# Moving more of the start-up adaLN column products from VectorE to TensorE: the per-chunk split of the shared weight ring, its counts and its unit loops

A Trainium2 kernel in raw Bass, reviewed for correctness before it was run.

## The reference

~~~python
import math
import jax, jax.numpy as jnp
from jax import lax
import numpy as np
D_MODEL = 2048
BATCH = 1
SEQ = 256
DEPTH = 2
N_MIXERS = 2
N_S5 = (DEPTH + 1) // 2
N_DSA = DEPTH // 2
S5_GROUP = 16
S5_GROUPS = D_MODEL // S5_GROUP
S5_STATE = 64
DT_MIN = 0.001
DT_MAX = 0.1
N_HEADS = 16
HEAD_DIM = D_MODEL // N_HEADS
IDX_HEADS = 16
IDX_DIM = 64
TOPK_MAX = 256
Q_BLOCK = 128
ROPE_THETA = 10000.0
DSA_IN = 3 * D_MODEL + IDX_HEADS * IDX_DIM + IDX_HEADS + IDX_DIM
D_FF = ((8 * D_MODEL // 3 + 255) // 256) * 256
ALPHA = (2.0 * DEPTH) ** 0.25
BETA = (8.0 * DEPTH) ** -0.25
LN_EPS = 1e-5
kernel_name = "hybrid_s5_dsa_deepnorm_adaln"
def layer_norm(x, g, b):
    xf = x.astype(jnp.float32)
    mu = jnp.mean(xf, axis=-1, keepdims=True)
    var = jnp.mean(jnp.square(xf - mu), axis=-1, keepdims=True)
    y = (xf - mu) * lax.rsqrt(var + LN_EPS)
    return (y * g.astype(jnp.float32) + b.astype(jnp.float32)).astype(x.dtype)
def rope_tables(positions, dim):
    inv = 1.0 / (ROPE_THETA ** (jnp.arange(0, dim, 2, dtype=jnp.float32) / dim))
    ang = positions.astype(jnp.float32)[..., None] * inv
    return jnp.cos(ang), jnp.sin(ang)
def apply_rope(x, cos, sin):
    half = x.shape[-1] // 2
    xf = x.astype(jnp.float32)
    x1, x2 = xf[..., :half], xf[..., half:]
    cs, sn = cos[:, :, None, :], sin[:, :, None, :]
    return jnp.concatenate([x1 * cs - x2 * sn, x2 * cs + x1 * sn], axis=-1).astype(x.dtype)
def s5_mixer(h, in_w, a_re, a_im, log_dt, b_re, b_im, c_re, c_im, d_skip, glu_w, glu_b):
    Bsz, L, D = h.shape
    f32 = jnp.float32
    u = h @ in_w
    ug = u.reshape(Bsz, L, S5_GROUPS, S5_GROUP).astype(f32).astype(jnp.complex64)
    lam = lax.complex(a_re.astype(f32), a_im.astype(f32))
    dt = jnp.exp(log_dt.astype(f32))[:, None]
    lam_bar = jnp.exp(lam * dt)
    bmat = lax.complex(b_re.astype(f32), b_im.astype(f32))
    b_bar = ((lam_bar - 1.0) / lam)[..., None] * bmat
    bu = jnp.einsum('gnp,blgp->lbgn', b_bar, ug)
    a_seq = jnp.broadcast_to(lam_bar, (L,) + lam_bar.shape)
    def combine(left, right):
        a_l, b_l = left
        a_r, b_r = right
        return a_r * a_l, a_r[:, None] * b_l + b_r
    _, states = lax.associative_scan(combine, (a_seq, bu), axis=0)
    cmat = lax.complex(c_re.astype(f32), c_im.astype(f32))
    y = jnp.real(jnp.einsum('gpn,lbgn->blgp', cmat, states)).reshape(Bsz, L, D)
    y = y + d_skip.astype(f32) * u.astype(f32)
    g = jax.nn.gelu(y).astype(h.dtype)
    z = g @ glu_w + glu_b
    val, gate = jnp.split(z, 2, axis=-1)
    return val * jax.nn.sigmoid(gate)
def dsa_mixer(h, cos_h, sin_h, cos_i, sin_i, in_w, out_w):
    Bsz, L, D = h.shape
    f32 = jnp.float32
    k_top = min(TOPK_MAX, L // 4)
    proj = h @ in_w
    q, k, v, qi, wi, ki = jnp.split(
        proj, [D, 2 * D, 3 * D, 3 * D + IDX_HEADS * IDX_DIM, 3 * D + IDX_HEADS * IDX_DIM + IDX_HEADS], axis=-1)
    q = apply_rope(q.reshape(Bsz, L, N_HEADS, HEAD_DIM), cos_h, sin_h)
    k = apply_rope(k.reshape(Bsz, L, N_HEADS, HEAD_DIM), cos_h, sin_h)
    v = v.reshape(Bsz, L, N_HEADS, HEAD_DIM)
    qi = apply_rope(qi.reshape(Bsz, L, IDX_HEADS, IDX_DIM), cos_i, sin_i)
    ki = apply_rope(ki[:, :, None, :], cos_i, sin_i)[:, :, 0, :]
    wi = wi * (IDX_HEADS ** -0.5)
    key_pos = jnp.arange(L)
    gather = jax.vmap(lambda arr, idx: arr[idx])
    def block(i):
        start = i * Q_BLOCK
        qb = lax.dynamic_slice_in_dim(q, start, Q_BLOCK, axis=1)
        qib = lax.dynamic_slice_in_dim(qi, start, Q_BLOCK, axis=1)
        wib = lax.dynamic_slice_in_dim(wi, start, Q_BLOCK, axis=1)
        qpos = start + jnp.arange(Q_BLOCK)
        causal = key_pos[None, :] <= qpos[:, None]
        s_idx = jnp.einsum('bqhd,bsd->bqhs', qib, ki, preferred_element_type=f32) * (IDX_DIM ** -0.5)
        score = jnp.einsum('bqh,bqhs->bqs', wib.astype(f32), jax.nn.relu(s_idx))
        score = jnp.where(causal[None], score, -jnp.inf)
        _, sel = lax.top_k(score, k_top)
        valid = sel <= qpos[None, :, None]
        kg = gather(k, sel)
        vg = gather(v, sel)
        logits = jnp.einsum('bqhd,bqkhd->bhqk', qb, kg, preferred_element_type=f32) * (HEAD_DIM ** -0.5)
        logits = jnp.where(valid[:, None], logits, -jnp.inf)
        p = jax.nn.softmax(logits, axis=-1).astype(v.dtype)
        ob = jnp.einsum('bhqk,bqkhd->bqhd', p, vg)
        return ob.reshape(Bsz, Q_BLOCK, D)
    out = lax.map(block, jnp.arange(L // Q_BLOCK))
    out = jnp.transpose(out, (1, 0, 2, 3)).reshape(Bsz, L, D)
    return out @ out_w
def swiglu(h, w_in, w_out):
    g, u = jnp.split(h @ w_in, 2, axis=-1)
    return (jax.nn.silu(g) * u) @ w_out
def setup_inputs(seed: int = 0) -> dict:
    key = jax.random.key(seed)
    ks = jax.random.split(key, 24)
    f32 = jnp.float32
    D = D_MODEL
    def nrm(k, shape, scale):
        return jax.random.normal(k, shape, f32) * scale
    x = nrm(ks[0], (BATCH, SEQ, D), 1.0)
    c = nrm(ks[1], (BATCH, D), 1.0)
    positions = (jax.random.randint(ks[2], (BATCH, 1), 0, 4096) + jnp.arange(SEQ)[None, :]).astype(jnp.int32)
    ada_w = nrm(ks[3], (DEPTH, D, 6 * D), 0.1 * D ** -0.5)
    ada_b = nrm(ks[4], (DEPTH, 6 * D), 0.01)
    ln_g = 1.0 + nrm(ks[5], (DEPTH, 2, D), 0.02)
    ln_b = nrm(ks[6], (DEPTH, 2, D), 0.02)
    s5_in_w = nrm(ks[7], (N_S5, D, D), D ** -0.5)
    n_idx = jnp.arange(S5_STATE, dtype=f32)
    s5_a_re = -0.5 * jnp.exp(nrm(ks[8], (N_S5, S5_GROUPS, S5_STATE), 0.05))
    s5_a_im = math.pi * n_idx + nrm(ks[9], (N_S5, S5_GROUPS, S5_STATE), 0.05)
    s5_log_dt = jax.random.uniform(ks[10], (N_S5, S5_GROUPS), f32, math.log(DT_MIN), math.log(DT_MAX))
    s5_b_re = nrm(ks[11], (N_S5, S5_GROUPS, S5_STATE, S5_GROUP), (2 * S5_GROUP) ** -0.5)
    s5_b_im = nrm(ks[12], (N_S5, S5_GROUPS, S5_STATE, S5_GROUP), (2 * S5_GROUP) ** -0.5)
    s5_c_re = nrm(ks[13], (N_S5, S5_GROUPS, S5_GROUP, S5_STATE), S5_STATE ** -0.5)
    s5_c_im = nrm(ks[14], (N_S5, S5_GROUPS, S5_GROUP, S5_STATE), S5_STATE ** -0.5)
    s5_d = nrm(ks[15], (N_S5, D), 1.0)
    s5_glu_w = nrm(ks[16], (N_S5, D, 2 * D), D ** -0.5)
    s5_glu_w = s5_glu_w.at[:, :, :D].multiply(BETA)
    s5_glu_b = nrm(ks[17], (N_S5, 2 * D), 0.01)
    dsa_in_w = nrm(ks[18], (N_DSA, D, DSA_IN), D ** -0.5)
    dsa_out_w = nrm(ks[19], (N_DSA, D, D), BETA * D ** -0.5)
    ffn_w_in = nrm(ks[20], (DEPTH, D, 2 * D_FF), D ** -0.5)
    ffn_w_out = nrm(ks[21], (DEPTH, D_FF, D), BETA * D_FF ** -0.5)
    return {"x": x, "c": c, "positions": positions, "ada_w": ada_w, "ada_b": ada_b,
            "ln_g": ln_g, "ln_b": ln_b, "s5_in_w": s5_in_w, "s5_a_re": s5_a_re, "s5_a_im": s5_a_im,
            "s5_log_dt": s5_log_dt, "s5_b_re": s5_b_re, "s5_b_im": s5_b_im, "s5_c_re": s5_c_re,
            "s5_c_im": s5_c_im, "s5_d": s5_d, "s5_glu_w": s5_glu_w, "s5_glu_b": s5_glu_b,
            "dsa_in_w": dsa_in_w, "dsa_out_w": dsa_out_w, "ffn_w_in": ffn_w_in, "ffn_w_out": ffn_w_out}
def reference(x, c, positions, ada_w, ada_b, ln_g, ln_b, s5_in_w, s5_a_re, s5_a_im, s5_log_dt,
              s5_b_re, s5_b_im, s5_c_re, s5_c_im, s5_d, s5_glu_w, s5_glu_b, dsa_in_w, dsa_out_w,
              ffn_w_in, ffn_w_out):
    cos_h, sin_h = rope_tables(positions, HEAD_DIM)
    cos_i, sin_i = rope_tables(positions, IDX_DIM)
    c_act = jax.nn.silu(c)
    for i in range(DEPTH):
        mod = c_act @ ada_w[i] + ada_b[i]
        sh1, sc1, g1, sh2, sc2, g2 = [m[:, None, :] for m in jnp.split(mod, 6, axis=-1)]
        h = x * (1.0 + sc1) + sh1
        j = i // N_MIXERS
        if i % N_MIXERS == 0:
            y = s5_mixer(h, s5_in_w[j], s5_a_re[j], s5_a_im[j], s5_log_dt[j], s5_b_re[j], s5_b_im[j],
                         s5_c_re[j], s5_c_im[j], s5_d[j], s5_glu_w[j], s5_glu_b[j])
        else:
            y = dsa_mixer(h, cos_h, sin_h, cos_i, sin_i, dsa_in_w[j], dsa_out_w[j])
        x = layer_norm(ALPHA * x + (1.0 + g1) * y, ln_g[i, 0], ln_b[i, 0])
        h = x * (1.0 + sc2) + sh2
        x = layer_norm(ALPHA * x + (1.0 + g2) * swiglu(h, ffn_w_in[i], ffn_w_out[i]), ln_g[i, 1], ln_b[i, 1])
    return x
_drawn_inputs = setup_inputs
def setup_inputs(seed=0):
    import zlib
    import numpy as np
    out = dict(_drawn_inputs(seed))
    spreads = {}
    factors = {'ada_b': 4.95,
     's5_a_re': 64.0,
     's5_a_im': 36.584,
     's5_log_dt': 37.856,
     's5_b_re': 48.496,
     's5_b_im': 51.208,
     's5_c_re': 49.584,
     's5_c_im': 49.576,
     's5_glu_b': 8.0}
    for name, (base, spread) in spreads.items():
        noise = np.random.default_rng([zlib.crc32(name.encode()), seed]).standard_normal(out[name].shape)
        drawn = base * np.exp(spread * noise) if base else spread * noise
        out[name] = __import__('jax').numpy.asarray(drawn.astype(out[name].dtype))
    for name, factor in factors.items():
        out[name] = (out[name] * factor).astype(out[name].dtype)
    return out
~~~

## The kernel before

This version passed the check below.

Parts that the change does not touch are left out, as marked.

~~~python
from contextlib import ExitStack
import numpy as np
import concourse.bass as bass
from concourse import mybir
F32 = mybir.dt.float32
F32R = mybir.dt.float32r
I32 = mybir.dt.int32
ALU = mybir.AluOpType
ACT = mybir.ActivationFunctionType
AXX = mybir.AxisListType.X
ds = bass.ds
P = 128
SEQ = 256
TOK = SEQ // P
D = 2048
KT = D // P
DEPTH = 2
HEADS = 16
HD = D // HEADS
IDX_HEADS = 16
IDX_DIM = 64
TOPK = min(256, SEQ // 4)
D_FF = 5632
GROUPS = 128
GSIZE = 16
STATE = 64
ALPHA = (2.0 * DEPTH) ** 0.25
LN_EPS = 1e-5
ROPE_THETA = 10000.0
NB = 512
UK = 2
RING = 4
CW = 1024
STAGE = 2 * D // CW
COLS = 2 * STAGE
AW = 512
AU = D // P
LAPS = AU // RING
SHARED = 2
COL_PE = SHARED * LAPS
COL_DVE = STAGE * AU - COL_PE
ARING = 8
G = D // AW
STREAM = [(0, 0, 2 * D, 0, None), (G, 0, 5 * D, 1, None), (2 * G, 1, 2 * D, 0, None),
          (3 * G, 1, 0, None, 4 * KT), (5 * G, 1, 3 * D, None, 6 * KT), (7 * G, 1, 5 * D, 1, None)]
STREAMED = 8 * G
TC = 64
PAIRS = GROUPS // 2
TWO_PI = 6.283185307179586
C1 = 6.28125
C2 = float(np.float32(int((TWO_PI - C1) * 2 ** 21) / 2 ** 21))
C3 = float(np.float32(TWO_PI - C1 - C2))
ROUND = 12582912.0
MASKED = -3.0e38
TAKEN = -3.3e38
UNSEEN = 1.0e30
def shape_constants():
    out = np.zeros((P, 98), np.float32)
    for at, dim in ((0, HD), (HD // 2, IDX_DIM)):
        power = np.arange(0, dim, 2, dtype=np.float32) / np.float32(dim)
        out[:, at:at + dim // 2] = np.float32(1.0) / np.power(np.float32(ROPE_THETA), power).astype(np.float32)
    odd = (np.arange(P) // GSIZE) % 2
    out[:, 96] = 1 - odd
    out[:, 97] = odd
    return out
def build(nc, x, c, positions, ada_w, ada_b, ln_g, ln_b, s5_in_w, s5_a_re, s5_a_im, s5_log_dt, s5_b_re, s5_b_im,
          s5_c_re, s5_c_im, s5_d, s5_glu_w, s5_glu_b, dsa_in_w, dsa_out_w, ffn_w_in, ffn_w_out, consts, out):
    ctx = ExitStack()
    with ctx:
        K = 1024
        MAP = {}
        top = [0]
        def region(name, size):
            MAP[name] = top[0]
            top[0] += size
        for name, size in (("xz", 16 * K), ("hT_hi", 16 * K), ("hT_lo", 16 * K), ("aT_hi", 16 * K), ("aT_lo", 16 * K),
                           ("w_raw", 16 * K), ("w_hi", 16 * K), ("w_lo", 16 * K), ("growA", 8 * K), ("growB", 8 * K),
                           ("ada_raw", 16 * K), ("ada_acc", 4 * K), ("brow", 4 * K), ("lnrow", 8 * K), ("stgA", 4 * K),
                           ("stgB", 4 * K), ("uT", 16 * K), ("ident", 512), ("ones", 512), ("parT", 512),
                           ("sin", 768), ("cos", 768), ("modcol", 768), ("phase", 3 * K), ("small", 768)):
            region(name, size)
        base = (nc.sbuf_base + 31) // 32 * 32
        ctx.enter_context(nc.sbuf_tensor("slab", [P, top[0] // 4], F32))
        def at(name, where, shape, dtype=F32, plus=0):
            return nc.alloc_sbuf_tensor_at(name, shape, dtype, offset=base + MAP[where] + plus)
        xz = at("xz", "xz", [P, TOK, D])
        hT_hi = at("hT_hi", "hT_hi", [P, KT, SEQ], F32R)
        hT_lo = at("hT_lo", "hT_lo", [P, KT, SEQ], F32R)
        aT_hi = at("aT_hi", "aT_hi", [P, KT, SEQ], F32R)
        aT_lo = at("aT_lo", "aT_lo", [P, KT, SEQ], F32R)
        w_raw = at("w_raw", "w_raw", [P, RING, UK, NB])
        w_hi = at("w_hi", "w_hi", [P, RING, UK, NB], F32R)
        w_lo = at("w_lo", "w_lo", [P, RING, UK, NB], F32R)
        grow = at("grow", "growA", [P, 2 * D])
        ada_raw = at("ada_raw", "ada_raw", [P, ARING, AW])
        ada_acc = at("ada_acc", "ada_acc", [P, AW])
        brow = at("brow", "brow", [P, AW])
        col_acc = [at("col_acc0", "ada_acc", [P, CW]), at("col_acc1", "brow", [P, CW])]
        col_row = at("col_row", "w_lo", [P, CW], plus=12 * K)
        col_raw = [at("col_raw0", "ada_raw", [P, RING, CW]), at("col_raw1", "w_raw", [P, RING, CW])]
        lnrow = at("lnrow", "lnrow", [P, 2, 2, NB])
        glub = at("glub", "lnrow", [P, 2, NB])
        stg = [at("stgA", "stgA", [P, TOK, NB]), at("stgB", "stgB", [P, TOK, NB])]
        ident = at("ident", "ident", [P, P])
        ones = at("ones", "ones", [P, P])
        parT = at("parT", "parT", [P, P])
        sin_t = at("sin_t", "sin", [P, 192])
        cos_t = at("cos_t", "cos", [P, 192])
        modcol = at("modcol", "modcol", [P, 4 * DEPTH * KT])
        csil = at("csil", "small", [P, KT])
        dcol = at("dcol", "small", [P, KT], plus=64)
        scol = at("scol", "small", [P, KT], plus=128)
        bcol = at("bcol", "small", [P, KT], plus=192)
        stats = at("stats", "small", [P, TOK, 4, 6], plus=256)
        mv = at("mv", "small", [P, TOK, 2], plus=448)
        rstd = at("rstd", "small", [P, TOK, 2], plus=480)
        wic = at("wic", "small", [P, TOK, IDX_HEADS], plus=512)
        soft = at("soft", "small", [P, 4, 4], plus=640)
        uT = at("uT", "uT", [P, KT, SEQ])
        st = [at("st0", "w_hi", [P, TC, 2, PAIRS]), at("st1", "growB", [P, TC, 2, PAIRS])]
# ... lines 121 to 136 left out
        def pre(name, shape, dtype=F32):
# ... lines 138 to 141 left out
            scratch[0] += (n + 31) // 32 * 32
            return t
        cst = pre("cst", [P, 98])
        parn = pre("parn", [P, P])
# ... lines 146 to 182 left out
        PS = [ctx.enter_context(nc.psum_tensor("psA", [P, TOK, NB], F32)),
              ctx.enter_context(nc.psum_tensor("psB", [P, TOK, NB], F32))]
        T = ctx.enter_context(nc.psum_tensor("psT", [P, 2, NB], F32))
        M = ctx.enter_context(nc.psum_tensor("psM", [P, 2, NB], F32))
        def sem(name):
            return ctx.enter_context(nc.semaphore(name))
# ... lines 189 to 210 left out
            sem("rec"), sem("states_ready"), sem("y_full"), sem("y_ready"), sem("g_ready"), sem("g_hi"), sem("s5_done"))
        idx_full, idx_relu, idx_read, sel_ready = sem("idx_full"), sem("idx_relu"), sem("idx_read"), sem("sel_ready")
        lg_full, lg_ready, exp_done, p_ready, pT_full, pT_ready, o_full, o_hi, o_ready = (
            sem("lg_full"), sem("lg_ready"), sem("exp_done"), sem("p_ready"), sem("pT_full"), sem("pT_ready"),
            sem("o_full"), sem("o_hi"), sem("o_ready"))
        out_ready, out_landed = sem("out_ready"), sem("out_landed")
        class Run:
            def __init__(self, kind, n, w, col, row=0, units=KT // UK, layer=0, part=0, ada=(), before=None):
                self.kind, self.n, self.w, self.row, self.units = kind, n, w, row, units
                self.col = col
                self.step = 2 * NB if col[1] - col[0] == NB else NB
                self.layer, self.part, self.before = layer, part, before
                self.ada = list(ada)
                self.blocks = 1 if kind == "ki" else 2
                self.per = self.blocks * units
                self.width = IDX_HEADS + IDX_DIM if kind == "ki" else NB
        s5_in = Run("u", 2, s5_in_w[0], (0, NB), ada=[(0, 2, 0)], before="x")
        glu = Run("glu", 4, s5_glu_w[0], (D, 0), ada=[(0, 2, 2), (2, 4, 4)], before="s5")
        runs = [s5_in, glu]
        parts = [4, 4, 3]
        for layer in range(DEPTH):
            if layer == 1:
                runs += [Run("rope", 4, dsa_in_w[0], (0, NB), layer=1, ada=[(0, 4, 21)], before="ln"),
                         Run("v", 2, dsa_in_w[0], (2 * D, 2 * D + NB), layer=1, ada=[(0, 2, 25)]),
                         Run("idx", 1, dsa_in_w[0], (3 * D, 3 * D + NB), layer=1, ada=[(0, 1, 27)]),
                         Run("ki", 1, dsa_in_w[0], (3 * D + IDX_HEADS * IDX_DIM, 0), layer=1),
                         Run("z", 2, dsa_out_w[0], (0, NB), layer=1, part=2, before="attention")]
            done = 0
            for part, n in enumerate(parts):
                ada = [[[(0, 2, 6), (2, 4, 8)], [(0, 4, 12)], [(0, 2, 18), (2, 3, 20)]], [[(0, 4, 28)], [], []]][layer][part]
                z_ada = [[[(0, 2, 10)], [(0, 2, 16)], []], [[], [], []]][layer][part]
                runs += [Run("ff", n, ffn_w_in[layer], (done * NB, D_FF + done * NB), layer=layer, part=part, ada=ada,
                             before="ln" if part == 0 else None),
                         Run("z", 2, ffn_w_out[layer], (0, NB), row=done * NB, units=2 * n, layer=layer, part=part,
                             ada=z_ada)]
                done += n
        attn_out_chunks = 7 * G
        assert SEQ // TC == STAGE
        attn_out = next(r for r in runs if r.before == "attention")
        unit = turn = hs = aT_parts = norms = 0
        roped = 1
        use = [0, 0]
        for r in runs:
            r.h0 = hs
            r.norm = norms
            if r.before in ("x", "ln"):
                r.hturn = turn
                turn += 4
                hs += 4
                norms += r.before == "ln"
            r.unit, r.turn, r.use, r.roped, r.aT0 = unit, turn, list(use), roped, aT_parts
            unit += r.per * r.n
            r.turns = {"u": 2, "rope": 2, "idx": 2, "ff": 1, "ki": 1}.get(r.kind, 0)
            turn += r.turns * r.n
            use[0] += r.n
            use[1] += r.n if r.blocks == 2 else 0
            roped += r.n * r.blocks if r.kind in ("rope", "idx", "ki") else 0
            aT_parts += r.n if r.kind == "ff" else 0
        runs[-1].final = True
        UNITS, TURNS, NORMS = unit, turn, norms
        AHEAD = RING - 1
        def iterations(eng, r):
            cuts = sorted({0, 1, r.n} | {a for a, b, q in r.ada} | {b for a, b, q in r.ada})
            for lo, hi in zip(cuts[:-1], cuts[1:]):
                q = next((q + lo - a for a, b, q in r.ada if a <= lo < b), None)
                if hi - lo == 1 or r is runs[0] or r is runs[-1]:
                    for i in range(lo, hi):
                        yield i, (None if q is None else q + i - lo), q
                else:
                    with eng.Fori(lo, hi) as i:
                        yield i, (None if q is None else i + (q - lo)), q
        def streamed(q_first):
            return next(e for e in reversed(STREAM) if e[0] <= q_first)
        def not_gates(q_first):
            return sum(streamed(q)[3] is None for q in range(q_first))
        def ada_at(n, per):
            return [k for k in range(AU) if 1 + k * (per - 5) // AU == n]
        def column_source(m):
            return m // (2 * STAGE), m // STAGE % 2 * 3 * D - m // STAGE * STAGE * CW
        def by_pe(m, k):
            return m < SHARED and k % RING == RING - 1
        def col_before(m, k):
            pe_units = sum(by_pe(n // AU, n % AU) for n in range(m * AU + k))
            return pe_units, m * AU + k - pe_units
        def closing(r, i):
            if not (isinstance(i, int) and i == 0):
                return r, i - 1
            before = runs.index(r) - 1
            return None if r.before or before < 0 else (runs[before], runs[before].n - 1)
        def closes(r):
            return r is runs[-1] or bool(runs[runs.index(r) + 1].before)
        def product(r, i, s):
            return r.unit + i * r.per + (s + 1) * r.units
        def cols(i, s):
            return ds(i * (2 * NB) + s * NB, NB)
        block = ctx.enter_context(nc.Block())
        @block.sync
        def _(sp):
            sp.dma_start(cst[:], consts).then_inc(in_landed, 16)
            sp.dma_start(cdn[0:KT], c.rearrange("b (t p) -> (b t) p", p=P)).then_inc(in_landed, 16)
            sp.dma_start(cdn[KT:2 * KT], s5_d.rearrange("b (t p) -> (b t) p", p=P)).then_inc(in_landed, 16)
            sp.dma_start(parn[0:64], ln_g.rearrange("i j (t p) -> (i j t) p", p=P)).then_inc(in_landed, 16)
            sp.dma_start(parn[64:128], ln_b.rearrange("i j (t p) -> (i j t) p", p=P)).then_inc(in_landed, 16)
            sp.dma_start(a_re[:], s5_a_re[0]).then_inc(in_landed, 16)
            sp.dma_start(a_im[:], s5_a_im[0]).then_inc(in_landed, 16)
            sp.dma_start(ldt[:], s5_log_dt[0].rearrange("(g o) -> g o", o=1)).then_inc(in_landed, 16)
            for row, c0 in ((0, 0), (32, 3 * D)):
                for layer in range(DEPTH):
                    sp.dma_start(biasn[64 * layer + row:64 * layer + row + 32],
                                 ada_b[layer, c0:c0 + 2 * D].rearrange("(a p) -> a p", p=P)).then_inc(bias_landed, 16)
            sp.dma_start(pos_i[:], positions.rearrange("b (a p) -> p (b a)", p=P), allow_slow_non_contiguous=True).then_inc(in_landed, 16)
            def column(first, i, step):
                at_ = first + i * step
                return at_ if isinstance(at_, int) else sp.snap(at_)
            def ada_unit(first, k, layer, col):
                if not (isinstance(first, int) and first + k < ARING):
                    sp.wait_ge(ada_used, first + (k - ARING + 1))
                sp.dma_start(ada_raw[:, k % ARING], ada_w[layer, k * P:(k + 1) * P, ds(col, AW)]
                             ).then_inc(ada_landed[k % ARING], 16)
            def col_unit(ring, k, layer, col):
                sp.dma_start(col_raw[ring][:, k % RING], ada_w[layer, k * P:(k + 1) * P, ds(col, CW)]
                             ).then_inc(col_landed[k % RING], 16)
            def first_col_unit(m, k):
                if m * AU + k >= RING:
                    last = divmod(m * AU + k - RING, AU)
                    if by_pe(*last):
                        sp.wait_ge(col_used, col_before(*last)[0] + 1)
                    else:
                        sp.wait_ge(col_summed, col_before(*last)[1] + 1)
                col_unit(0, k, 0, m * CW)
            def w_unit(r, n, s, k, col):
                row = r.row + k * UK * P
                sp.dma_start(w_raw[:, n % RING, :, 0:r.width],
                             r.w[row:row + UK * P, ds(col, r.width)].rearrange("(k p) n -> p k n", p=P)
                             ).then_inc(w_landed[n % RING], 16)
            for k in range(AU):
                first_col_unit(0, k)
                if k == 3:
                    sp.dma_start(Bnat[0][:], s5_b_re[0]).then_inc(b_landed, 16)
                    sp.dma_start(Bnat[1][:], s5_b_im[0]).then_inc(b_landed, 16)
                if k == 5:
                    for ri, src in ((0, s5_c_re), (1, s5_c_im)):
                        sp.dma_start(Cnat[ri][:], src[0].rearrange("(t g) q n -> (g q) t n", g=8)).then_inc(cm_landed, 16)
            for k in range(AU):
                first_col_unit(1, k)
            sp.dma_start(xz[:], x.rearrange("b (a p) d -> p (b a) d", p=P)).then_inc(x_landed, 16)
            for n in range(RING):
                w_unit(runs[0], n, 0, n, 0)
            for m in range(2, STAGE):
                for k in range(AU):
                    first_col_unit(m, k)
            for r in runs:
                if r is runs[0]:
                    sp.wait_ge(col_used, COL_PE)
                    sp.wait_ge(col_summed, COL_DVE)
                if r is glu:
                    sp.wait_ge(w_lo_ready, glu.unit)
                    layer, c0 = column_source(STAGE)
                    with sp.Fori(STAGE, 2 * STAGE) as m:
                        col, used = column(c0, m, CW), column(COL_PE - STAGE * AU, m, AU)
                        for k in range(AU):
                            sp.wait_ge(col_used, used + (k - RING + 1))
                            col_unit(1, k, layer, col)
                for i, q, q_first in iterations(sp, r):
# ... lines 375 to 380 left out
                    for n in range(r.per):
                        s, k = divmod(n, r.units)
                        first = isinstance(i, int) and i == 0 and n < RING
                        early = r is glu and n == r.units - 1
                        if first and r is glu:
                            sp.wait_ge(col_used, COL_PE + STAGE * AU + (n - RING + 1))
                        elif not (first and r is runs[0]) and not (r is glu and n == r.units):
                            sp.wait_ge(w_lo_ready, u + (n - RING + 1 + early))
                        if not (first and r is runs[0]):
                            w_unit(r, n, s, k, col[s])
                        if q is not None:
# ... lines 392 to 401 left out
        def _(pool):
# ... lines 403 to 411 left out
            def load_brow(q, q_first):
                chunk0, layer, c0, gate, _ = streamed(q_first)
                if gate is None:
                    return
                if not (isinstance(q, int) and q == 0):
                    pool.wait_ge(chunk_stored, q)
# ... lines 418 to 428 left out
            for r in runs:
# ... lines 430 to 446 left out
                if r is s5_in:
                    pool.wait_ge(col_added, STAGE)
                for i, q, q_first in iterations(pool, r):
                    if r.kind == "glu":
# ... lines 451 to 458 left out
        def _(act):
# ... lines 460 to 499 left out
            def read_T(r, i, k, dst, hi=False):
                act.wait_ge(T_full, r.turn + i * r.turns + (k + 1))
                n = dst.shape[1] if len(dst.shape) > 2 else 1
                src = T[:].rearrange("p a (b t) -> p (a b) t", t=SEQ)
                src = src[:, 0:n] if len(dst.shape) > 2 else src[:, 0]
                ins = nc.scalar.activation(dst, src, ACT.Copy)
                ins.then_inc(T_hi if hi else T_free, 1)
            def s5():
# ... lines 508 to 521 left out
                for ch in range(SEQ // TC):
# ... lines 523 to 535 left out
                    if ch >= 1:
                        gelu(ch - 1)
                act.wait_ge(col_used, COL_PE + STAGE * AU)
                act.wait_ge(y_full, SEQ // TC - 1)
                for c in range(STAGE):
                    row = slice(32 * c, 32 * c + 1)
                    ins = nc.scalar.activation(col_row[row, :], M[row].rearrange("p a n -> p (a n)"), ACT.Copy)
# ... lines 543 to 551 left out
            def attention():
# ... lines 553 to 563 left out
                for a in range(TOK * HEADS + 2):
                    if a < TOK * HEADS:
                        N = (a // HEADS + 1) * P
# ... lines 567 to 571 left out
                    if 1 <= a <= TOK * HEADS:
                        b = a - 1
                        N = (b // HEADS + 1) * P
# ... lines 575 to 644 left out
        def _(vec):
            V = nc.vector
# ... lines 647 to 675 left out
            def col_unit(m, k):
                n = col_before(m, k)[1]
                acc = col_acc[m % 2]
                vec.wait_ge(col_landed[k % RING], (m * LAPS + k // RING + 1) * 16)
                if k == 0:
                    if m >= 2:
                        vec.wait_ge(col_added, m - 1)
                    V.tensor_scalar(acc[:], col_raw[0][:, 0], csil[:, 0:1], None, ALU.mult).then_inc(col_summed, 1)
                else:
                    vec.wait_ge(col_summed, n)
                    V.scalar_tensor_tensor(out=acc[:], in0=col_raw[0][:, k % RING], scalar=csil[:, k:k + 1],
                                           in1=acc[:], op0=ALU.mult, op1=ALU.add).then_inc(col_summed, 1)
            def col_units(m, first, end):
                for k in range(first, end):
                    if not by_pe(m, k):
                        col_unit(m, k)
            def store_columns():
                vec.wait_ge(col_added, STAGE)
                c = slice(0, STAGE * (CW // P))
                link(V.tensor_copy(modcol[:, c], M[:, 0, c]))
            vec.sem_inc(rope_ready, 1)
# ... lines 697 to 710 left out
            LIM = 3.1415925
# ... lines 712 to 767 left out
            for n in range(8):
# ... lines 769 to 776 left out
                if n % 2:
                    col_units(1, 4 * (n // 2), 4 * (n // 2) + 4)
            for m in range(2, STAGE):
                col_units(m, 0, AU)
            store_columns()
# ... lines 782 to 799 left out
            def normalise(g):
                for t in range(TOK):
                    ins = V.tensor_scalar(xz[:, t, g * NB:(g + 1) * NB], xz[:, t, g * NB:(g + 1) * NB], mv[:, t, 0:1],
                                          rstd[:, t, 1:2], ALU.subtract, ALU.mult)
                return ins
            def make_h(r):
                if r.before == "ln":
# ... lines 807 to 826 left out
            def s5():
# ... lines 828 to 868 left out
                for s in range(2):
                    c = slice((STAGE + 2 * s) * (CW // P), (STAGE + 2 * s + 2) * (CW // P))
                    part = modcol[:, c].rearrange("p (a b) -> p a b", a=2)
                    ins = V.tensor_tensor(part, part, PS[s][:, :, 0:CW // P], ALU.add)
                link(ins)
                gelu_lo(SEQ // TC - 1)
            def rope(r, i, s, heads, half, table):
# ... lines 876 to 880 left out
                for t in range(TOK):
# ... lines 882 to 893 left out
                    if t < TOK - 1:
                        link(ins)
                return ins
            def links(r):
                return {"u": (0, 0), "v": (0, 0), "ff": (0, 0), "z": (2, 2) if r.part == 2 else (1, 1), "glu": (1, 3),
                        "rope": (3, 3), "idx": (3, 3), "ki": (0, 4)}[r.kind]
            def attention():
# ... lines 901 to 904 left out
                for t in range(TOK):
                    N = (t + 1) * P
# ... lines 907 to 927 left out
                A = TOK * HEADS
# ... lines 929 to 933 left out
                for a in range(A + 1):
                    if a < A:
                        t = a // HEADS
                        N = (t + 1) * P
# ... lines 938 to 944 left out
                    if a >= 1:
                        b = a - 1
                        N = (b // HEADS + 1) * P
# ... lines 948 to 954 left out
            def chain_at(r, i, s):
                chain[0] = r.chain + i * sum(links(r)) + s * links(r)[0]
            def finish(r, i, s):
                full = r.use[s] + i + 1
# ... lines 959 to 1000 left out
                                    aT_hi[:, ds(i * 4, 4)].rearrange("p a t -> p (a t)").bitcast(F32), ALU.subtract
                                    ).then_inc(T_free, 1)
            for r in runs:
                if r.before == "s5":
                    s5()
                elif r.before == "attention":
                    attention()
                if r is runs[0] or r is glu:
                    for n in range(AHEAD):
                        lo_unit(r.unit, n)
                if r.before in ("x", "ln"):
                    make_h(r)
                if r.before == "x":
                    vec.wait_ge(T_full, r.hturn + 4)
                    link(V.tensor_scalar(xz[:].rearrange("p a d -> p (a d)"), xz[:].rearrange("p a d -> p (a d)"), ALPHA,
                                         None, ALU.mult))
                before = runs[runs.index(r) - 1]
                r.chain = chain[0] if r.before else before.chain + before.n * sum(links(before))
                for i, q, q_first in iterations(vec, r):
                    u = r.unit + i * r.per
                    stop = isinstance(i, int) and i == r.n - 1 and (r is runs[0] or r is runs[-1])
                    last = closing(r, i)
                    for n in range(r.per):
                        if n == 0 and last:
                            chain_at(*last, 1)
                            finish(*last, last[0].blocks - 1)
                        if r.blocks == 2 and n == r.units:
                            chain_at(r, i, 0)
                            finish(r, i, 0)
                        if not (stop and n + AHEAD >= r.per):
                            lo_unit(u, n + AHEAD)
                        if r.before == "ln" and isinstance(i, int) and i == 0 and n in (3, 6, 9, 12):
                            affine(r.norm, n // 3 - 1, ALPHA)
                        if q is not None:
                            for kk in ada_at(n, r.per):
                                ada_unit(q, kk)
                            if n == r.per - 1:
                                store_chunk(q, q_first)
                        if n == 3 and last:
                            turned(*last, last[0].blocks - 1)
                        if r.kind == "glu" and n == r.units + 2:
                            vec.wait_ge(sigmoid_done, i + 1)
                            chain_at(r, i, 0)
                            g = grow[:, ds(i * NB, NB)].unsqueeze(1).to_broadcast([P, TOK, NB])
                            link(V.tensor_tensor(stg[0][:], stg[0][:], g, ALU.mult))
                if closes(r):
                    chain_at(r, r.n - 1, 1)
                    finish(r, r.n - 1, r.blocks - 1)
                    turned(r, r.n - 1, r.blocks - 1)
            moments(NORMS)
            for chunk in range(4):
                link(normalise(chunk))
                affine(NORMS, chunk, 1.0, last=out_ready)
        @block.tensor
        def _(pe):
            MM = nc.tensor.matmul
            def turn_T(full, wait, src):
                for sem_, value in wait:
                    pe.wait_ge(sem_, value)
                if not (isinstance(full, int) and full == 1):
                    pe.wait_ge(T_free, full - 1)
                for t in range(TOK):
                    for j in range(4):
                        ins = nc.tensor.transpose(T[:, j // 2, (j % 2) * SEQ + t * P:(j % 2) * SEQ + (t + 1) * P],
                                                  src(t, j), ident[:])
                ins.then_inc(T_full, 1)
            def sum_chunk(q, q_first):
                pe.wait_ge(ada_used, (q + 1) * AU)
                if not (isinstance(q, int) and q == 0):
                    pe.wait_ge(chunk_stored, q)
                if streamed(q_first)[3] is not None:
                    ins = MM(M[:, 1], ones[:], ada_acc[:], start=True, stop=True)
                else:
                    for j in range(AW // P):
                        ins = MM(M[:, 1, j:j + 1], ada_acc[:, j * P:(j + 1) * P], ones[:, 0:1], start=True, stop=True)
                ins.then_inc(chunk_summed, 1)
            def col_product(m, j, unit, by, stop):
                return MM(M[:, 0, m * (CW // P) + j:m * (CW // P) + j + 1], unit[:, j * P:(j + 1) * P], by,
                          start=False, stop=stop)
            def col_units(m, first, end):
                for k in range(first + RING - 1, end, RING):
                    pe.wait_ge(col_landed[k % RING], m * (16 * AU // RING) + 16 * (k // RING + 1))
                    for j in range(CW // P):
                        ins = col_product(m, j, col_raw[0][:, k % RING], csil[:, k:k + 1], False)
                    ins.then_inc(col_used, 1)
            def col_sums(m):
                pe.wait_ge(col_summed, col_before(m + 1, 0)[1])
                for j in range(CW // P):
                    ins = col_product(m, j, col_acc[m % 2], ones[:, 0:1], m == STAGE - 1 and j == CW // P - 1)
                ins.then_inc(col_added, 1)
            def col_row_chunk(m):
                row = 32 * (m - STAGE)
                for k in range(AU):
                    pe.wait_ge(col_landed[k % RING], m * (16 * AU // RING) + 16 * (k // RING + 1))
                    for h in range(2):
                        ins = MM(M[row:row + 1, h], csil[:, k:k + 1], col_raw[1][:, k % RING, h * NB:(h + 1) * NB],
                                 start=k == 0, stop=k == AU - 1)
                    ins.then_inc(col_used, 1)
            pe.wait_ge(constants, 2)
            pe.wait_ge(in_landed, 16 * 9)
            nc.tensor.transpose(M[:, 0, 0:2 * KT], cdn[:], ident[0:2 * KT, 0:2 * KT])
            pe.wait_ge(bias_landed, 64)
            nc.tensor.transpose(M[:, 0, 2 * P:3 * P], biasn[:], ident[:])
            nc.tensor.transpose(M[:, 0, P:2 * P], parn[:], ident[:]).then_inc(pe_prep, 1)
            pe.wait_ge(act_prep, 4)
            pe.wait_ge(bias_ready, 1)
            MM(M[:, 0, 0:STAGE * (CW // P)], ident[:], modcol[:, 0:STAGE * (CW // P)], start=True, stop=False)
            col_units(0, 0, AU - RING)
            pe.wait_ge(dve_prep, 3)
            nc.tensor.transpose(M[:, 1, 0:P], lam_twice[0][:].rearrange("p a n -> p (a n)"), ident[:]).then_inc(pe_prep, 1)
            nc.tensor.transpose(M[:, 1, P:2 * P], lam_twice[1][:].rearrange("p a n -> p (a n)"), ident[:]).then_inc(pe_prep, 1)
            for n in range(8):
                if n >= 4:
                    pe.wait_ge(dve_prep, 6 + n - 4)
                ri, p4 = divmod(n, 4)
                for k in range(4):
                    ins = nc.tensor.transpose(PS[n % 2][:, n // 2 % 2, k * P:(k + 1) * P],
                                              Bbar[ri][:, 4 * p4 + k].rearrange("p a n -> p (a n)"), ident[:])
                ins.then_inc(pe_prep, 1)
            col_units(0, AU - RING, AU)
            col_sums(0)
            col_units(1, 0, AU)
            for n in range(16):
                if n < 4:
                    pe.wait_ge(dve_prep, 13)
                else:
                    pe.wait_ge(act_prep, 6 + n - 4)
                ri, j4 = divmod(n % 8, 4)
                for k in range(4):
                    j = 4 * j4 + k
                    src = Bdiag[ri][:, 4 * j:4 * j + 4].rearrange("p g a k -> p (g a k)") if n < 8 else \
                        Cmask[ri][:, j].rearrange("p a n -> p (a n)")
                    ins = nc.tensor.transpose(PS[n % 2][:, n // 2 % 2, k * P:(k + 1) * P], src, ident[:])
                ins.then_inc(pe_prep, 1)
            pe.wait_ge(dve_prep, 5)
            for m in range(1, STAGE):
                col_sums(m)
            def s5():
                for ch in range(SEQ // TC + 1):
                    if ch < SEQ // TC:
                        for f in range(KT):
                            if f % 4 == 0:
                                pe.wait_ge(uc_ready, 4 * ch + f // 4 + 1)
                            if ch or f >= 4:
                                pe.wait_ge(bu_read, KT * ch + f - 3)
                            elif f == 0:
                                for s in range(2):
                                    pe.wait_ge(ps_free[s], s5_in.n)
                            for ri in range(2):
                                ins = MM(PS[f % 4 // 2][:, f % 2, ri * 4 * TC:(ri + 1) * 4 * TC], Btab[ri][:, f, :],
                                         uc[:, f // 4 % 2, f % 4].rearrange("p g t -> p (g t)"), start=True, stop=True)
                            ins.then_inc(bu_full, 1)
                    if ch >= 1:
                        if ch == 1:
                            pe.wait_ge(chunk_stored, 2)
                        col_row_chunk(STAGE + ch - 1)
                        b = (ch - 1) % 2
                        pe.wait_ge(states_ready, ch)
                        if ch >= 2:
                            pe.wait_ge(y_ready, ch - 1)
                        for f in range(KT):
# ... lines 1162 to 1167 left out
                pe.wait_ge(rows_read, 1)
                for c in range(STAGE):
                    for j in range(CW // P):
                        ins = MM(PS[c // 2][:, c % 2, j:j + 1], col_row[32 * c:32 * c + 1, j * P:(j + 1) * P],
                                 ones[32 * c:32 * c + 1, 0:1], start=True, stop=True)
                ins.then_inc(rows_turned, 1)
            def attention():
# ... lines 1175 to 1178 left out
                for t in range(TOK):
                    N = (t + 1) * P
# ... lines 1181 to 1187 left out
                A = TOK * HEADS
                pe.wait_ge(idx_relu, n)
                pe.wait_ge(chunk_stored, attn_out_chunks)
                def logits(a):
                    t, h = divmod(a, HEADS)
                    N = (t + 1) * P
# ... lines 1194 to 1285 left out
_INS = ["x", "c", "positions", "ada_w", "ada_b", "ln_g", "ln_b", "s5_in_w", "s5_a_re", "s5_a_im", "s5_log_dt", "s5_b_re",
        "s5_b_im", "s5_c_re", "s5_c_im", "s5_d", "s5_glu_w", "s5_glu_b", "dsa_in_w", "dsa_out_w", "ffn_w_in", "ffn_w_out"]
def kernel(**inputs):
# ... lines 1289 to 1292 left out
    for name in _INS:
        a = np.ascontiguousarray(inputs[name])
        arrays[f"in_{name}"] = a
        args.append(nc.dram_tensor(f"in_{name}", a.shape, mybir.dt.from_np(a.dtype), kind="ExternalInput").ap())
    arrays["in_consts"] = shape_constants()
    args.append(nc.dram_tensor("in_consts", (P, 98), F32, kind="ExternalInput").ap())
    args.append(nc.dram_tensor("out", (1, SEQ, D), F32, kind="ExternalOutput").ap())
    build(nc, *args)
    r = run_bass_kernel_spmd(nc, [arrays], core_ids=[0])
    return r.results[0]["out"]
~~~

## The change

The first modulation columns are built from 64 weight units streamed through a four-slot ring. VectorE scales and accumulates most units, and TensorE multiplies the rest directly into PSUM. The change gives TensorE two ring slots in chunk 0 and one in chunk 1 through `PE_SLOTS = [2, 1]`, so VectorE does 52 units instead of 56 during the start-up it shares with the S5 preparation. `by_pe`, `COL_PE` and the TensorE unit loop all derive from that list, so the DMA queue, VectorE and TensorE keep one view of who consumes each unit.

~~~diff
--- before.py
+++ after.py
@@ -31,14 +31,13 @@
 UK = 2
 RING = 4
 CW = 1024
 STAGE = 2 * D // CW
-COLS = 2 * STAGE
 AW = 512
 AU = D // P
 LAPS = AU // RING
-SHARED = 2
-COL_PE = SHARED * LAPS
+PE_SLOTS = [2, 1]
+COL_PE = sum(PE_SLOTS) * LAPS
 COL_DVE = STAGE * AU - COL_PE
 ARING = 8
 G = D // AW
 STREAM = [(0, 0, 2 * D, 0, None), (G, 0, 5 * D, 1, None), (2 * G, 1, 2 * D, 0, None),
@@ -287,9 +286,9 @@
             return [k for k in range(AU) if 1 + k * (per - 5) // AU == n]
         def column_source(m):
             return m // (2 * STAGE), m // STAGE % 2 * 3 * D - m // STAGE * STAGE * CW
         def by_pe(m, k):
-            return m < SHARED and k % RING == RING - 1
+            return m < len(PE_SLOTS) and k % (RING // PE_SLOTS[m]) == RING // PE_SLOTS[m] - 1
         def col_before(m, k):
             pe_units = sum(by_pe(n // AU, n % AU) for n in range(m * AU + k))
             return pe_units, m * AU + k - pe_units
         def closing(r, i):
@@ -1077,9 +1076,9 @@
             def col_product(m, j, unit, by, stop):
                 return MM(M[:, 0, m * (CW // P) + j:m * (CW // P) + j + 1], unit[:, j * P:(j + 1) * P], by,
                           start=False, stop=stop)
             def col_units(m, first, end):
-                for k in range(first + RING - 1, end, RING):
+                for k in (k for k in range(first, end) if by_pe(m, k)):
                     pe.wait_ge(col_landed[k % RING], m * (16 * AU // RING) + 16 * (k // RING + 1))
                     for j in range(CW // P):
                         ins = col_product(m, j, col_raw[0][:, k % RING], csil[:, k:k + 1], False)
                     ins.then_inc(col_used, 1)
~~~

## The check

The check is the build for the chip, then a run in the instruction-level simulator with its race detector on. The run must end, and the outputs must be finite and agree with the reference within bounds. The ways it can end:

A. it passes
B. a data race: two accesses to the same memory (SBUF, PSUM or DRAM) that nothing orders, a PSUM bank conflict among them
C. a semaphore race: a wait that different increments can meet, or an increment or clear that is not ordered with a wait and can change what the wait sees
D. deadlock or hang: instructions wait on each other for ever, whether the build finds the cycle, the simulator stops, or the run times out
E. NaN or inf turns up in an output or on the way
F. wrong values: finite, but they differ from the reference by more than the check allows
G. a read of memory that was never written or still holds another tile's data, or an access out of bounds
H. the build refuses the kernel: no space, an operand or instruction that the hardware rules do not allow, or a check of the builder such as low-precision accumulation
I. the chip stops the program with an error

## The review, before the run

**Ownership and totals.** With `RING // PE_SLOTS[m]`, TensorE takes the odd k of chunk 0 (8 units) and k = 3, 7, 11, 15 of chunk 1 (4 units). `COL_PE` is 12 and `COL_DVE` is 52. VectorE skips exactly the units that `by_pe` names, and TensorE iterates over the same predicate. k = 0 stays with VectorE in every chunk, so `acc` is still initialised by the `tensor_scalar`. The later waits on `COL_PE + STAGE * AU`, and the loop's `column(COL_PE - STAGE * AU, m, AU)`, shift consistently.

**Ring slots and races.** Each refill waits for the consumer of the unit four earlier, on `col_used` or `col_summed` with the count from `col_before`. Slot 1 goes from TensorE in chunk 0 to VectorE in chunk 1. The refill of unit (1,1) waits for TensorE's unit (0,13), and VectorE waits for `col_landed[1]` at 80. Only one DMA per slot is in flight, and each semaphore keeps one producer. No race found.

**PSUM and numerics.** The products add to disjoint columns of `M[:, 0]` with `start=False` after the `start=True` seed, as before. Moving units between engines only changes the order of fp32 sums. `col_sums(0)` waits for `col_summed` at 8, which matches VectorE's eight units.

**Removed names.** No visible line uses `COLS` or `SHARED` any more. A use in an omitted part would fail the build, but that is unlikely.

**Order of progress across engines.** This place deserves the least trust. The SP queue issues in order, so a VectorE unit needs every TensorE unit at least four positions earlier.

Within chunk 0, VectorE's k = 6, 10 and 14 now need TensorE's 1, 5 and 9. All of these lie in TensorE's first batch, `col_units(0, 0, AU - RING)`. That batch needs VectorE's units only up to 6, as before. It leaves `col_used` at 6.

Units 13 and 15 belong to the second batch, `col_units(0, AU - RING, AU)`. That batch stands after the eight Bbar transpose groups, which wait `pe.wait_ge(dve_prep, 6 + n - 4)`: 8 for n = 6 and 9 for n = 7.

Those values come from VectorE's `for n in range(8)` loop. The four PSUM slots, the wait of 6 at n = 4 and the final wait of 13 fit one increment per trip, from 5 to 13. The trip bodies are omitted, so this is inferred.

That loop also runs `col_units(1, 4 * (n // 2), 4 * (n // 2) + 4)` on odd n. At n = 1, `dve_prep` is 7 and VectorE enters units (1,0), (1,1) and (1,2).

- Unit (1,1) is number 17, so SP first waits for unit 13. `by_pe(0, 13)` is now true and the wait is `col_used >= 7`.
- `col_used` is 6. Unit 13 comes only after TensorE's group n = 6, which waits for `dve_prep >= 8`.
- `dve_prep` reaches 8 only on VectorE's trip n = 2, which comes after unit (1,1).

VectorE waits for the DMA, SP for TensorE, and TensorE for VectorE. The cycle is closed.

In the old split, unit 13 belonged to VectorE. The first chunk-1 refill gated on the second TensorE batch was (1,3), which waits for unit 15. VectorE first felt it at (1,4), on trip n = 3, when `dve_prep` could already be 9. The old order therefore just worked. The new slot moves that dependence forward by two VectorE trips, while TensorE's second batch stays where it was.

Only an omitted loop that evacuates the Bbar groups before this one would break the cycle. The count from 6 to 13 makes that improbable.

Chances: A 7%, B 2%, C 2%, D 85%, E 0.5%, F 1%, G 0.5%, H 1.5%, I 0.5%.

Forecast: D

## The result

The version deadlocked.

~~~text
DeadlockException: Deadlock detected!
simulate(): machine quiescent with 52 timeline(s) still parked — deadlock:
  core 0 I-14638: parked on DeviceAcquire { device: Engine { engine: PE, component: WAIT_STAGE }, role: OTHER, parts: DeviceParts { mask: 65535, mode: 0 } }
  core 0 I-14638: parked on SemWait { wait: SyncWait { sync_type: semaphore, id: 157, ant_name: Some("dve_prep"), wait_mode: sem_ge_imm, wait_value: Some(8), wait_reg: None }, receive_overhead_ns: 29 }
  core 0 I-14639: parked on DeviceAcquire { device: Engine { engine: PE, component: WAIT_STAGE }, role: OTHER, parts: DeviceParts { mask: 65535, mode: 0 } }
  core 0 I-14640: parked on DeviceAcquire { device: Engine { engine: PE, component: WAIT_STAGE }, role: OTHER, parts: DeviceParts { mask: 65535, mode: 0 } }
  core 0 I-14641: parked on DeviceAcquire { device: Engine { engine: PE, component: WAIT_STAGE }, role: OTHER, parts: DeviceParts { mask: 65535, mode: 0 } }
  core 0 I-14643: parked on DeviceAcquire { device: Engine { engine: PE, component: WAIT_STAGE }, role: OTHER, parts: DeviceParts { mask: 65535, mode: 0 } }
  core 0 I-14644: parked on DeviceAcquire { device: Engine { engine: PE, component: WAIT_STAGE }, role: OTHER, parts: DeviceParts { mask: 65535, mode: 0 } }
  core 0 I-14645: parked on DeviceAcquire { device: Engine { engine: PE, component: WAIT_STAGE }, role: OTHER, parts: DeviceParts { mask: 65535, mode: 0 } }
  core 0 I-14646: parked on DeviceAcquire { device: Engine { engine: PE, component: WAIT_STAGE }, role: OTHER, parts: DeviceParts { mask: 65535, mode: 0 } }
  core 0 I-14652: parked on DeviceAcquire { device: Engine { engine: PE, component: ISSUE_QUEUE }, role: OTHER, parts: DeviceParts { mask: 65535, mode: 0 } }
  core 0 I-203: parked on SemWait { wait: SyncWait { sync_type: semaphore, id: 127, ant_name: Some("col_used"), wait_mode: sem_ge_imm, wait_value: Some(7), wait_reg: None }, receive_overhead_ns: 0 }
  core 0 I-3658: parked on SemWait { wait: SyncWait { sync_type: semaphore, id: 124, ant_name: Some("col_added"), wait_mode: sem_ge_imm, wait_value: Some(4), wait_reg: None }, receive_overhead_ns: 8 }
  core 0 I-3825: parked on SemWait { wait: SyncWait { sync_type: semaphore, id: 155, a
~~~

## The repair

A later version passed the same check. Against the failing version:

~~~diff
--- before.py
+++ after.py
@@ -1103,26 +1103,27 @@
             nc.tensor.transpose(M[:, 0, P:2 * P], parn[:], ident[:]).then_inc(pe_prep, 1)
             pe.wait_ge(act_prep, 4)
             pe.wait_ge(bias_ready, 1)
             MM(M[:, 0, 0:STAGE * (CW // P)], ident[:], modcol[:, 0:STAGE * (CW // P)], start=True, stop=False)
             col_units(0, 0, AU - RING)
             pe.wait_ge(dve_prep, 3)
             nc.tensor.transpose(M[:, 1, 0:P], lam_twice[0][:].rearrange("p a n -> p (a n)"), ident[:]).then_inc(pe_prep, 1)
             nc.tensor.transpose(M[:, 1, P:2 * P], lam_twice[1][:].rearrange("p a n -> p (a n)"), ident[:]).then_inc(pe_prep, 1)
             for n in range(8):
+                if n == 4:
+                    col_units(0, AU - RING, AU)
                 if n >= 4:
                     pe.wait_ge(dve_prep, 6 + n - 4)
                 ri, p4 = divmod(n, 4)
                 for k in range(4):
                     ins = nc.tensor.transpose(PS[n % 2][:, n // 2 % 2, k * P:(k + 1) * P],
                                               Bbar[ri][:, 4 * p4 + k].rearrange("p a n -> p (a n)"), ident[:])
                 ins.then_inc(pe_prep, 1)
-            col_units(0, AU - RING, AU)
             col_sums(0)
             col_units(1, 0, AU)
             for n in range(16):
                 if n < 4:
                     pe.wait_ge(dve_prep, 13)
                 else:
                     pe.wait_ge(act_prep, 6 + n - 4)
                 ri, j4 = divmod(n % 8, 4)
                 for k in range(4):
~~~

## Which parts matter

Each of these was run through the same check:

- only the part of the repair at lines 1112 to 1112 (from `if n >= 4:`) of the failing version: failed with a data race ("RaceCondition: Single-core race (core 0) / READ(col_raw0_64) without proper synchronization with prior op WRITE(col_raw0_64) that updates col_landed1 to 96, but this READ only waited on col_landed1 >= 80. The prior op is SDMA packets on HWDGE queue of SP (qSPDynamicHW) engines 0,1,2,3,4,5,6,7,8,9,10,11,12,13,14,15 (#38 on engine 0). / Prior Instruction I-211 :  SP DMACopy wait:S[col_summed]>=10 out=[dt.float32@col_raw0_64_set+1024:[[4096, 128], [1, 1024]]] in=[dt.float32@in_ada_w_set+7865344:[[12288, 128], [1, 1024]]] queue=qSPDynamicHW mode=Copy oob_is_")
- only the part of the repair at lines 1119 to 1119 (from `col_units(0, AU - RING, AU)`) of the failing version: deadlocked, as before

## Why

**The fault.** `PE_SLOTS = [2, 1]` together with `by_pe` gives unit k = 13 of chunk 0 to TensorE. The batch that consumes it, `col_units(0, AU - RING, AU)`, stayed behind the eight Bbar transpose groups on TensorE. VectorE's later trips depend on that unit, and the transpose groups depend on those trips.

**The places in code order.**

- TensorE runs `col_units(0, 0, AU - RING)` first. Under the new split this consumes k = 1, 3, 5, 7, 9 and 11, so `col_used` becomes 6. Then come the eight groups. Groups n = 4 to 7 wait for `dve_prep` at 6, 7, 8 and 9. Only after them comes the batch with units 13 and 15.
- SP issues the ring in order. Unit (1,1) is number 17 and reuses the slot of number 13. Six TensorE units precede number 13, so `sp.wait_ge(col_used, col_before(*last)[0] + 1)` asks for 7. No other refill of this ring asks for 7.
- VectorE runs `for n in range(8)` and calls `col_units(1, 4 * (n // 2), 4 * (n // 2) + 4)` on odd n. At n = 1 that includes unit (1,1). The increment that takes `dve_prep` to 8 belongs to trip n = 2, which is later in VectorE's order.

So VectorE in trip 1 waits for unit (1,1) to land. SP, which would issue it, waits for TensorE's unit 13. TensorE, before it reaches unit 13, waits for VectorE's trip 2.

The message shows two sides directly: `col_used` with `wait_value: Some(7)`, and a PE wait on `dve_prep` with `wait_value: Some(8)`. TensorE had passed group n = 5, which needs 7, so `dve_prep` stood at exactly 7. That agrees with the inferred count of one increment per trip, and the printed loop puts a trip's column units last in its body, after the increment. The wait on `col_added` at 4 is a consequence: `col_sums` stands still later on TensorE.

**Why the old split passed.** Unit 13 was VectorE's. The first chunk-1 refill that needed the late batch was (1,3), which reuses the slot of unit 15. VectorE met that block at (1,4), in trip n = 3, after `dve_prep` had reached 9. TensorE could finish all eight groups and reach the batch.

**The repair.** The inserted `if n == 4:` lines run the batch before the first wait on VectorE's trips, so units 13 and 15 no longer stand behind the waits for `dve_prep` at 6 to 9. The deleted `col_units(0, AU - RING, AU)` is the same batch at its old place. The insertion removes the cycle, and the deletion keeps the batch from running twice. This is a cure, since every unit is still multiplied once into the same `M[:, 0]` columns.

The part runs agree.

- The deletion alone leaves units 13 and 15 with no consumer, and it deadlocked.
- The insertion alone no longer ended in the deadlock. The prior op in its race waits for `S[col_summed]>=10`, which is the refill for unit (1,5). It is gated on VectorE having summed (1,1), the unit that could not land before. The read that had only waited for 80 fits the second copy of unit 13 reading slot 1 while (1,5) lands there: its own wait asks for 64, and the 80 would reach TensorE through its `dve_prep` waits for 8 and 9, which come after VectorE's unit (1,1). The message does not name the reading engine, so this is an inference. The second copy would also push `col_used` two too high.

**Not settled.** VectorE's own parked wait lies beyond the cut end of the message. Placing the batch just before group n = 6 should also break the cycle by the counts above, but that was not run.

## On a chip

It would hang on a chip too: the three waits follow from program order alone, so no timing lets them through. This rests on the code and on the Trainium skill's "Debugging Trainium Hangs", which lists an unsatisfiable set of semaphore waits among the causes of a kernel hang; no run on a chip is shown.

## The review in hindsight

The review forecast D, named the cycle, and gave the 7 for `col_used` and the 8 for `dve_prep` that the message prints. The deciding step was to number the ring across the chunk boundary: "Unit (1,1) is number 17, so SP first waits for unit 13. `by_pe(0, 13)` is now true and the wait is `col_used >= 7`." It then placed unit 13 after group n = 6 on TensorE and set the wait for 8 against VectorE's trip 2.

The comparison with the old split also held. It explained why the same late batch had been harmless when only unit 15 was in it.

The review marked the count of one `dve_prep` increment per trip as inferred. The message agrees with it: TensorE had passed the wait for 7 and stood at the wait for 8. The review also noted that the second batch "stayed where it was", and moving that batch is what the repair does. No real flaw shows.

## What to carry to other kernels

When work on a shared in-order ring moves from one engine to another, correct totals are not enough. For each refill, find the new consumer's place in its own program and list every wait that stands before it. Follow those waits across the boundary between chunks, because a slot's next user may sit inside a loop that the new consumer is itself waiting on. When a batch is moved to break such a cycle, its old copy must go as well: leaving both in place here turned the deadlock into a data race.
